# A change to a kernel

A Trainium2 kernel in raw Bass. Each change is traced through the code before it is run; then its result is given, and at the end why.

## The inputs

From the reference program:

~~~python
D_MODEL = 2048
BATCH = 1
SEQ = 256
DEPTH = 1
DEC_BATCH = 8
DEC_SEQ = 4
PAST_LEN = 1024
PAGE_SIZE = 128
HEAD_DIM = 64
D_MIX = D_MODEL
D_ATT = D_MIX // 4
D_SSD = D_MIX // 2
D_LRU = D_MIX - D_ATT - D_SSD
H_ATT = D_ATT // HEAD_DIM
H_SSD = D_SSD // HEAD_DIM
SSD_GROUPS = 2
SSD_STATE = 128
SSD_CHUNK = 128
CONV_W = 4
SSD_CONV_DIM = D_SSD + 2 * SSD_GROUPS * SSD_STATE
LRU_BLOCKS = D_LRU // HEAD_DIM
LRU_BW = D_LRU // LRU_BLOCKS
LRU_C = 8.0
D_FF = ((8 * D_MODEL // 3 + 127) // 128) * 128
Q_BLOCK = 128
RMS_EPS = 1e-6
IN_SIZES = (D_ATT, D_ATT, D_ATT, H_ATT, D_SSD, SSD_CONV_DIM, H_SSD, D_LRU, D_LRU)
N_IN = sum(IN_SIZES)
kernel_name = "hymba_fox_ssd_rglru_macaron_step"
F32 = jnp.float32
~~~

The reference program's inputs, by name, type and shape:

~~~text
x_prompt: float32 [1, 256, 2048]
x_sample: float32 [8, 4, 2048]
cache_k: float32 [1, 80, 128, 8, 64]
cache_v: float32 [1, 80, 128, 8, 64]
cache_logf: float32 [1, 80, 128, 8]
page_table: int32 [8, 8]
state_ssd: float32 [1, 8, 16, 64, 128]
state_ssd_conv: float32 [1, 8, 3, 1536]
state_lru: float32 [1, 8, 512]
state_lru_conv: float32 [1, 8, 3, 512]
ffn1_norm: float32 [1, 2048]
ffn1_w_gate: float32 [1, 2048, 5504]
ffn1_w_up: float32 [1, 2048, 5504]
ffn1_w_down: float32 [1, 5504, 2048]
mix_norm: float32 [1, 2048]
w_in: float32 [1, 2048, 5144]
fox_b_f: float32 [1, 8]
ssd_conv_w: float32 [1, 4, 1536]
ssd_conv_b: float32 [1, 1536]
ssd_dt_bias: float32 [1, 16]
ssd_a_log: float32 [1, 16]
ssd_d: float32 [1, 16]
ssd_norm: float32 [1, 1024]
lru_conv_w: float32 [1, 4, 512]
lru_conv_b: float32 [1, 512]
lru_w_a: float32 [1, 8, 64, 64]
lru_b_a: float32 [1, 512]
lru_w_x: float32 [1, 8, 64, 64]
lru_b_x: float32 [1, 512]
lru_lambda: float32 [1, 512]
w_out: float32 [1, 2048, 2048]
ffn2_norm: float32 [1, 2048]
ffn2_w_gate: float32 [1, 2048, 5504]
ffn2_w_up: float32 [1, 2048, 5504]
ffn2_w_down: float32 [1, 5504, 2048]
final_norm: float32 [2048]
~~~

## The kernel

This version passes the check below. Parts that the changes do not touch are left out, as marked.

~~~python
from contextlib import ExitStack
import numpy as np
import concourse.bass as bass
from concourse import mybir
F32 = mybir.dt.float32
F32R = mybir.dt.float32r
I32 = mybir.dt.int32
ACT = mybir.ActivationFunctionType
ALU = mybir.AluOpType
AX = mybir.AxisListType
P = 128
D = 2048
KT = D // P
NP_, ND, NT = 256, 8, 4
NS = ND * NT
N = NP_ + NS
DFF = 5504
FT = DFF // P
GROUPS = (15, 15, 13)
HG = max(GROUPS)
EPS = 1e-6
H_ATT, H_SSD, HD, ST = 8, 16, 64, 128
PAGE, PAGES = 128, 8
PAST = PAGE * PAGES
POOLP = 80
VRING = 4
SEGW = 3 * P + NS
CW = 4
HC = CW - 1
XBC, DSSD, DLRU = 1536, 1024, 512
XT_, LT_ = XBC // P, DLRU // P
LRU_C = 8.0
O_Q, O_K, O_V, O_F, O_Z = 0, 512, 1024, 1536, 1544
O_XBC, O_DT, O_G, O_U = 2568, 4104, 4120, 4632
BIG = 1.0e30
MIX = 1
IN_TILES, OUT_TILES = 41, 32
LOADS = 4
R_CW, R_CB, R_LW, R_LB, R_BA, R_BX, R_LAM, R_NRM = 0, 48, 60, 76, 80, 84, 88, 92
NPAR = 100
AT = {}
class Plan:
    def __init__(self, nc, at, end):
        self.nc, self.at, self.end = nc, at, end
    def __call__(self, name, shape, dtype=F32):
        size = 4 * int(np.prod(shape[1:]))
        t = self.nc.alloc_sbuf_tensor_at(name, list(shape), dtype, offset=self.at)
        AT[name] = self.at
        self.at += -(-size // 32) * 32
        assert self.at <= self.end, (name, self.at, self.end)
        return t
def build(nc, I, O):
    ctx = ExitStack()
    sems = {}
    def sem(name):
        if name not in sems:
            sems[name] = ctx.enter_context(nc.semaphore(name))
        return sems[name]
# ... lines 59 to 77 left out
    XAT = fixed.at
    xT = fixed("xT", [P, KT, N])
    ARENA = fixed.at
    ffn = Plan(nc, ARENA, SB1)
    h_hi = ffn("h_hi", [P, HG, N], F32R)
    h_lo = ffn("h_lo", [P, HG, N], F32R)
    sg = ffn("sg", [P, 2, N])
    hm = ffn("hm", [P, 2, N])
    fin = Plan(nc, ARENA, SB1)
    mix = Plan(nc, XAT, SB1)
    kpage = mix("kpage", [P, 4, 512])
    qblk = mix("qblk", [P, 4, 4, 32])
    vpage = mix("vpage", [P, VRING, 512])
    kts = mix("kts", [P, 2, 512])
    bias = mix("bias", [P, PAST])
    assert mix.at == AT["vpage"] + 2 * VRING * 2048
    vpages = Plan(nc, AT["vpage"], mix.at)("vpages", [P, 2 * VRING, 512])
    ps = mix("ps", [P, PAST + NS])
    att_o = ps[:, 0:512]
# ... lines 97 to 101 left out
    masks = mix("masks", [P, 2, NS])
    A1 = mix.at
    pid = mix("pid", [1, ND * PAGES], I32)
    lfo = mix("lfo", [P, 3, H_ATT])
# ... lines 106 to 109 left out
    sc48 = mix("sc48", [P, 3, N])
    nat = mix("nat", [P, 3, 144])
    nat_e = mix("nat_e", [P, 48])
    negc = mix("negc", [P, N])
# ... lines 114 to 133 left out
    LATE = mix.at
    xsT = mix("xsT", [P, 12, N])
    attT = mix("attT", [P, 4, N])
    uT = mix("uT", [P, 4, N])
    gT = mix("gT", [P, 4, N])
    pro = Plan(nc, LATE, SB1)
    xnat = pro("xnat", [P, 3, D])
    gnat = pro("gnat", [64, P])
    pnat = pro("pnat", [NPAR, P])
    early = Plan(nc, LATE, SB1)
    lfp = early("lfp", [64, PAGE, H_ATT])
    sfx = early("sfx", [64, H_ATT, PAGE + 1])
    later = early("later", [64, 64])
    hin = Plan(nc, AT["attT"], AT["gnat"])
    histn = hin("histn", [HC * ND, 16 * P])
    h0n = hin("h0n", [ND, DLRU])
    ep = Plan(nc, XAT, A1)
    lru_r = ep("lru_r", [P, 4, N])
    lru_i = ep("lru_i", [P, 4, N])
    assert ep.at <= AT["vpage"]
    ep = Plan(nc, ARENA, A1)
    xsn = ep("xsn", [P, 3, DSSD])
    bnat = ep("bnat", [P, 3, 256])
    cbm = ep("cbm", [P, 2, SEGW])
    zT = ep("zT", [P, 8, N])
    lst = ep("lst", [P, 4, 9])
    lseg = ep("lseg", [P, 2, SEGW])
    mseg = ep("mseg", [P, 2, SEGW])
    sst = ep("sst", [P, 2, 512])
    hout = Plan(nc, AT["vpage"], ARENA)("hout", [P, 2, 512])
    bexp = Plan(nc, AT["xn_hi"] + 4 * 4 * N, AT["xn_lo"])("bexp", [2 * NS, 2, ND, P])
    snew = Plan(nc, AT["sst"], A1)("snew", [P, 2, 512])
    def over(other, name, shape):
        return Plan(nc, AT[other], SB1)(name, shape)
    h0 = Plan(nc, AT["xn_lo"] + 4 * 4 * N, AT["ident"])("h0", [P, 4, 512])
    grs = over("lwa", "grs", [P, 3, 2, N])
    m_hi = Plan(nc, AT["lseg"], A1)("m_hi", [P, 8, N], F32R)
    m_lo = Plan(nc, AT["attT"], AT["gT"])("m_lo", [P, 8, N], F32R)
    h0t = over("gT", "h0t", [P, 2, 512])
    ys = over("uT", "ys", [P, 1024])
    lrs = over("lwa", "lrs", [P, 512])
    gsq = over("xsn", "gsq", [P, 2, NS])
    fin.at += 4 * KT * N
    yT = Plan(nc, AT["xn_hi"], AT["xn_lo"])("yT", [P, KT, N])
    ynat = fin("ynat", [P, 3, D])
    bank = [ctx.enter_context(nc.psum_tensor(f"bank{i}", [P, 512], F32)) for i in range(8)]
    STAT = 7
    seg, at = {}, 0
    for f in range(2):
        for g, n in enumerate(GROUPS):
            for what, m in (("up", 2 * n), ("down", KT)):
                seg[what, f, g] = at
                at += m
        if f == 0 and MIX:
            seg["in"], seg["out"] = at, at + IN_TILES
            at += IN_TILES + OUT_TILES
    FF0 = {(f, g): f * FT + sum(GROUPS[:g]) for f in range(2) for g in range(3)}
    XA0 = {(f, g): (f * 3 + g) * KT + f * MIX * OUT_TILES for f in range(2) for g in range(3)}
    XO0 = 3 * KT
    NORM = {"ffn1": (0, 0, 0), "mix": (1, XO0, 1), "ffn2": (1 + MIX, XA0[1, 0], 2), "final": (2 + MIX, XA0[1, 2] + KT, 3)}
    FN = [NORM["ffn1"][0], NORM["ffn2"][0]]
    def cols(w, k0, nk, c0, width=P):
        rows = w.rearrange("(k p) c -> p k c", p=P)
        return rows[:, k0:k0 + nk, bass.ds(c0, width)]
    def tile_ap(buf, slot, nk):
        return buf[:, slot, 0:nk * P]
    WG = [I["ffn1_w_gate"][0], I["ffn2_w_gate"][0]]
    WU = [I["ffn1_w_up"][0], I["ffn2_w_up"][0]]
    WD = [I["ffn1_w_down"][0], I["ffn2_w_down"][0]]
    IN0, OUT0 = seg["in"], seg["out"]
    T_Q, T_K, T_V, T_X, T_U, T_G, T_Z = 1, 5, 9, 13, 25, 29, 33
    IN_COL = [O_F] + [o + P * j for o, c in ((O_Q, 4), (O_K, 4), (O_V, 4), (O_XBC, 12), (O_U, 4), (O_G, 4), (O_Z, 8))
                      for j in range(c)]
    x_save = nc.dram_tensor("x_save", [P, KT, N], F32, kind="Internal").ap()
    suf_d = nc.dram_tensor("suf_d", [ND, H_ATT, PAST], F32, kind="Internal").ap()
    SC, CS, WDC = 0, 1, 2
    SR = slice(32, 48)
    SX = slice(NS, 2 * NS)
    def sampled(ap):
        return ap.rearrange("p (b t) -> p b t", t=NT)
    def strided(ap, at, *dims):
        return bass.AP(ap.tensor, ap.offset + at, [list(ap.ap[0])] + [list(d) for d in dims])
    def windows(ap, at):
        return strided(ap, at, (HC + NT, ND), (1, NT))
    STEPS = [("in", 0), ("in", 1), ("in", 2), ("gates", 0), ("in", 3), ("gates", 1), ("in", 4), ("gates", 2), ("in", 5)]
    STEPS += [("turn_gates",), ("in", 6), ("lam",), ("in", 7), ("suffix",)]
    STEPS += [("in", t) for t in range(8, T_X + 1)] + [("turn_kv",)]
    tiles = iter(range(T_X + 1, IN_TILES))
    def tile():
        return [("in", next(tiles))]
    for n in range(H_ATT + 2):
        STEPS += [("prompt", n)] + [("keys", n)] * (n < PAGES) + [("keys_end", 0)] * (n == PAGES) + [("max", 0)] * (n > PAGES) + tile()
    STEPS += [("probs", 0)]
    for n in range(PAGES):
        STEPS += [("values", n)] + [("scale", 0)] * (n == PAGES - 1) + [("keys", PAGES + n)] + tile()
    STEPS += [("merge_heads", 0), ("keys_end", 1)] + tile() + [("max", 1)] + tile() + [("probs", 1)]
    for what, pages in (("lru_gates", (8, 9)), ("lru_decay", (10,)), ("lru_scan", (11, 12)), ("lru_out", (13,))):
        STEPS += [(what,)] + [("values", n) for n in pages] + tile()
    STEPS += [("values", 14), ("values", 15), ("scale", 1)] + tile() + [("merge_heads", 1)]
    heads = iter(range(H_SSD + 2))
    def ssd(n):
        return [("ssd", next(heads)) for _ in range(n)]
    STEPS += [("turn_x", b) for b in range(3)] + [("scores",), ("hist", 0), ("hist", 1)] + tile()
    STEPS += [("hist", 2), ("hist", 3)] + ssd(2) + tile()
    STEPS += ssd(2) + [("in", IN_TILES), ("merge", 0)]
    outs = iter(range(KT))
    for n, h in enumerate(heads):
        STEPS += [("ssd", h)] + ([("out", next(outs))] if n % 2 == 0 else [])
    STEPS += [("decay_x",), ("out", next(outs)), ("state", 0), ("state", 1)]
    for u in range(2 * ND + 1):
        STEPS += [("unit", u)] + ([("out", next(outs))] if u in (2, 6, 10) else [])
        STEPS += [("gate_prompt", u // 2) if u % 2 == 0 else ("sum_prompt", u // 2)] * (u < 2 * ND)
    rest = [("out", n) for n in outs]
    STEPS += [("carry",)] + rest[0:1]
    for n in range(4):
        STEPS += [("groups", n)] + rest[1 + n:2 + n if n < 3 else None]
    JOB = {}
    for step in STEPS:
        what, i = step[0], step[-1]
        names = {"suffix": [("later",)], "turn_gates": [("nat",), ("dec",)],
                 "turn_kv": [(x, b) for b in range(3) for x in "kv"],
                 "keys": [("kt", u) for u in range(4 * i, 4 * i + 4)] if what == "keys" else [],
                 "probs": [("pt", i, q) for q in range(3)], "merge_heads": [("heads", i)],
                 "lru_gates": [(x, c) for c in range(4) for x in ("r", "i")],
                 "hist": [("hist", i)], "lru_out": [("lru_state",)],
                 "turn_x": [("x", i, 0), ("x", i, 1), ("b", i)], "scores": [("cb", 0), ("cb", 1)],
                 "state": [("state", i)], "carry": [("ys",)], "groups": [("mean",)] if i == 0 else []}.get(what, [])
        if what == "prompt":
            names = [("sc", i)] * (i < H_ATT) + [("p", i - 1)] * (1 <= i <= H_ATT) \
                + [("pv", i - 2)] * (i >= 2)
        if what == "ssd":
            names = [("acs", i)] * (i < H_SSD) + [("y", (i - 3) // 2)] * (i >= 3 and i % 2)
        if what == "unit":
            names = ([("ht", i)] if i < 2 * ND else []) + ([("up", i - 1)] if i else [])
        for name in names:
            JOB[name] = len(JOB)
    def page_of(u):
        return (u // 32 * 4 + u % 4) * PAGES + u % 32 // 4
    def key_slot(r):
        return kts[:, r, :] if r < 2 else kvn[:, r - 2, 0:512]
    def value_slot(u):
        w = u - 32
        if w < 0:
            return u % VRING, u // VRING + 1
        slot = w % (2 * VRING)
        return slot, w // (2 * VRING) + 1 + (32 // VRING if slot < VRING else 0)
    def in_bank(t):
        return bank[t % 2 if t else 4]
    def side(*name):
        return bank[5 + JOB[name] % 3]
    def claim(pe, *name):
        j = JOB[name]
        if j >= 3:
            pe.wait_ge(sem(f"side_read{j % 3}"), j // 3)
        return side(*name)
    def side_done(*name):
        return sem(f"side_done{JOB[name] % 3}")
    def side_read(*name):
        return sem(f"side_read{JOB[name] % 3}")
    def take(eng, *name):
        eng.wait_ge(side_done(*name), JOB[name] // 3 + 1)
        return side(*name)
    def copied(eng, *name):
        eng.wait_ge(side_read(*name), JOB[name] // 3 + 1)
    def h0_of(name, u):
        t = I[name] if name in I else O[name]
        return t[0, 4 * (u % 2):4 * (u % 2) + 4, u // 2 * 2:u // 2 * 2 + 2].rearrange("b e p n -> (e p) b n")
    def copies(ap, n):
        return ap.unsqueeze(1).to_broadcast([ap.shape[0], n, ap.shape[1]])
    def copied_rows(b):
        return P if b < 2 else 2 * NS
    def seg_slot(h):
        return mseg[:, h % 3, :] if h % 3 < 2 else mseg3[:]
    def spread(ap, n):
        return ap.unsqueeze(2).to_broadcast([ap.shape[0], ap.shape[1], n])
    def back(ap):
        step, n = ap.ap[-1]
        return bass.AP(ap.tensor, ap.offset + step * (n - 1), [list(d) for d in ap.ap[:-1]] + [[-step, n]])
    def rows_of(blk):
        return P if blk < 2 else NS
    def toks(blk):
        return slice(blk * P, blk * P + rows_of(blk))
    PAIRS = ((slice(0, NP_), 0, slice(0, NP_)), (slice(NP_, 3 * P), 1, slice(P, NP_)),
             (slice(3 * P, SEGW), 2, slice(NP_, N)))
    block = ctx.enter_context(nc.Block())
    @block.sync
    def _(sp):
# ... lines 321 to 323 left out
        def load(base, it4, j, src, nk):
            i = base + j + it4
            if not isinstance(i, int) or i >= LOADS:
                sp.wait_ge(sem("lo_done"), i - LOADS + 1)
            elif i == 1:
                sp.wait_ge(sem("x_loaded1"), 16)
            elif i:
                sp.wait_ge(sem(f"raw_ready{i - 1}"), 16)
            slot = (base + j) % LOADS
            sp.dma_start(tile_ap(wraw, slot, nk).rearrange("p (k c) -> p k c", k=nk), src)\
                .then_inc(sem(f"raw_ready{slot}"), 16)
        for f in range(2):
# ... lines 336 to 351 left out
            if f == 0 and MIX:
# ... lines 353 to 360 left out
                def load_out(part, it4, j):
                    slot = (OUT0 + j) % LOADS
                    sp.wait_ge(sem("lo_done"), it4 + (OUT0 + part * KT + j - LOADS + 1))
                    for a, q in enumerate(((0, 3), (1, 2))[part]):
                        sp.dma_start(wraw[:, slot, a * 512:(a + 1) * 512].rearrange("p (k c) -> p k c", k=4),
                                     wo[:, q, :, bass.ds(it4 * P + j * P, P)])\
                            .then_inc(sem(f"wo_half{slot}" if a else f"raw_ready{slot}"), 16)
                def load_mix(n):
                    if n < IN_TILES:
                        load(IN0, 0, n, cols(win, 0, KT, IN_COL[n], P), KT)
                    else:
                        n -= IN_TILES
                        load_out(n // KT, 0, n % KT)
                def load_page(buf, slot, name, u):
                    at = page_of(u)
                    page = sp.value_load(pid[0:1, at:at + 1], min_val=0, max_val=POOLP - 1)
                    sp.dma_start(buf[:, slot, :],
                                 I[name][0].rearrange("n s h d -> (n s) (h d)")[bass.ds(page * PAGE, PAGE), :])\
                        .then_inc(sem(f"{name}_loaded{slot}"), 16)
                def value_page_free(u):
                    w = u - 32
                    if 4 <= w < 8:
                        sp.wait_ge(sem("scores_read"), 2)
                    elif w >= 8:
                        sp.wait_ge(sem("vpage_used"), u - 2 * VRING + 1)
                    elif u >= VRING:
                        sp.wait_ge(sem("vpage_used"), u - VRING + 1)
                def load_h0(u):
                    sp.dma_start(h0[:, u % 4, :].rearrange("q (j n) -> q j n", j=4), h0_of("state_ssd", u))\
                        .then_inc(sem(f"h0_loaded{u % 4}"), 16)
                AHEAD = LOADS - 1
# ... lines 392 to 446 left out
        for q in range(2):
            sp.wait_ge(sem(f"hist_stored{q}"), 64)
            sp.wait_ge(sem(f"snew_stored{q}"), 16 * ND)
        sp.wait_ge(sem("lru_stored"), 16 * 2)
        sp.wait_ge(sem("state_stored"), 16 * 2)
    @block.gpsimd
    def _(pool):
# ... lines 454 to 502 left out
        def sum_square(n, k):
            pool.wait_ge(sem("squared"), n * KT + k + 1)
            if isinstance(k, int) and k == 0:
                if n:
                    pool.wait_ge(sem("stat_ready"), n)
                pool.tensor_copy(ssum[:], sq[:, 0, :]).then_inc(sem("summed"), 1)
            else:
                raise AssertionError
        def sum_rest(n, k, odd):
            pool.wait_ge(sem("squared"), n * KT + k + 1)
            pool.wait_ge(sem("summed"), n * KT + k)
            pool.tensor_tensor(ssum[:], ssum[:], sq[:, odd, :], ALU.add).then_inc(sem("summed"), 1)
        def sums(n):
            sum_square(n, 0)
            sum_rest(n, 1, 1)
            with pool.Fori(1, KT // 2) as it:
                sum_rest(n, it * 2, 0)
                sum_rest(n, it * 2 + 1, 1)
# ... lines 521 to 555 left out
        KO, VO = [O["k_prompt"][0, 0], O["k_sample"][0]], [O["v_prompt"][0, 0], O["v_sample"][0]]
        for step in STEPS:
# ... lines 558 to 588 left out
            elif what == "lru_out":
                copied(pool, "lru_state")
                pool.dma_start(O["lru_state_prompt"][0], lrs[0:1, :]).then_inc(sem("lru_stored"), 16)
                pool.dma_start(O["lru_state_sample"][0], lrs[1:1 + ND, :]).then_inc(sem("lru_stored"), 16)
            elif what == "state":
                copied(pool, "state", i)
                pool.dma_start(O["ssd_state_prompt"][0, 0, 8 * i:8 * i + 8].rearrange("(j e) p n -> (e p) j n", e=2),
                               sst[:, i, :].rearrange("q (j n) -> q j n", j=4)).then_inc(sem("state_stored"), 16)
            elif what == "ssd" and 1 <= i <= H_SSD:
                h = i - 1
# ... lines 599 to 609 left out
    def _(pe):
# ... lines 611 to 643 left out
        def stat(n):
            pe.wait_ge(sem("summed"), (n + 1) * KT)
            pe.matmul(bank[STAT][:, 0:N], ones[:], ssum[:], start=True, stop=True).then_inc(sem("stat_ready"), 1)
        def products(out, slot, k, nk, rhs_hi, rhs_lo):
            hi = whi[:, slot, k * P:(k + 1) * P]
            lo = wlo[:, slot, k * P:(k + 1) * P]
            pe.matmul(out, hi, rhs_hi, start=k == 0, stop=False)
            pe.matmul(out, lo, rhs_hi, start=False, stop=False)
            return pe.matmul(out, hi, rhs_lo, start=False, stop=k == nk - 1)
        def up_pair(f, base, it4, m, first_norm):
            for j in range(2):
                i = base + it4 + 2 * m + j
                pe.wait_ge(sem("lo_done"), i + 1)
                for k in range(KT):
                    if first_norm and j == 0:
                        pe.wait_ge(sem("xn_ready"), FN[f] * KT + k + 1)
                    last = products(bank[(base + 2 * m + j) % 4][:, 0:N], (base + j) % 2, k, KT,
                                    xn_hi[:, k, :], xn_lo[:, k, :])
                last.then_inc(sem("w_used"), 1)
                if first_norm and j == 1 - f:
                    stat(FN[f])
        def mix_tensor():
            def one_row(rows, r, n=P):
                return ident[rows, r:r + 1].to_broadcast([rows.stop - rows.start, n])
            def turn(out, src, n=P):
                return pe.transpose(out, src, ident[0:n, 0:n])
            def turn_copies(out, src, many, n=P):
                if many == 1:
                    return turn(out, src, n)
                for r in range(many):
                    m = pe.matmul(out[r * NS:(r + 1) * NS, :], src, ident[0:n, 0:n], start=True, stop=True)
                return m
            def in_tile(t):
                i = IN0 + t
                pe.wait_ge(sem("lo_done"), i + 1)
                if t >= 3:
                    pe.wait_ge(sem("in_taken"), t - 1)
                for k in range(KT):
                    if t == 0:
                        pe.wait_ge(sem("xn_ready"), KT + k + 1)
                    last = products(in_bank(t)[:, 0:N], i % 2, k, KT, xn_hi[:, k, :], xn_lo[:, k, :])
                last.then_inc(sem("w_used"), 1)
                if t == 0:
                    stat(1)
            def prompt_pv(h):
                to = claim(pe, "pv", h)[(h % 2) * HD:(h % 2 + 1) * HD, :]
                at = (h % 2) * 384
                v = slice(512 + h * HD, 512 + (h + 1) * HD)
                copied(pe, "p", h)
                pe.matmul(to[:, 0:P], kvn[:, 0, v], pts[:, at:at + P], start=True, stop=True)
                pe.matmul(to[:, P:NP_], kvn[:, 0, v], pts[:, at + P:at + NP_], start=True, stop=False)
                m = pe.matmul(to[:, P:NP_], kvn[:, 1, v], pts[:, at + NP_:at + 384], start=False, stop=True)
                m.then_inc(side_done("pv", h), 1)
# ... lines 697 to 739 left out
            for step in STEPS:
# ... lines 741 to 749 left out
                elif what == "turn_gates":
                    to = claim(pe, "nat")
                    pe.wait_ge(sem("decay_ready"), 1)
                    for b in range(3):
                        for pl in range(3):
                            src = sc48[0:48, pl, toks(b)]
                            turn_copies(to[:, b * 144 + pl * 48:b * 144 + pl * 48 + 48], src, 1 if b < 2 else 2, 48)
                    turn_copies(to[:, 432:480], e48[0:48, :], 4, 48).then_inc(side_done("nat"), 1)
                    to = claim(pe, "dec")
                    for j in range(8):
# ... lines 760 to 898 left out
                elif what == "state":
                    to = claim(pe, "state", i)
                    pe.wait_ge(sem("xw_ready"), 1)
                    for j in range(4):
                        c = 4 * i + j
                        for b in range(2):
                            m = pe.matmul(to[:, j * P:(j + 1) * P], xsn[:, b, c * P:(c + 1) * P], bnat[:, b, i * ST:(i + 1) * ST],
                                          start=b == 0, stop=b == 1)
                    m.then_inc(side_done("state", i), 1)
                elif what == "unit":
                    if i < 2 * ND:
# ... lines 910 to 914 left out
                    if i:
# ... lines 916 to 922 left out
                        for q in range(4):
                            m = pe.matmul(bank[2 + c // 4][NS * q:NS * (q + 1), c % 4 * P:(c % 4 + 1) * P],
                                          cpad[:, c // 4, b0 + q, :], h0t[:, u % 2, q * P:(q + 1) * P],
                                          start=b0 == 0, stop=b0 > 0)
                        m.then_inc(sem("h0t_used"), 1)
                elif what == "carry":
                    to = claim(pe, "ys")
# ... lines 930 to 937 left out
                        .then_inc(sem("prompt_mean"), 1)
# ... lines 939 to 1004 left out
    def _(act):
# ... lines 1006 to 1010 left out
        rows = ((R_CW, I["ssd_conv_w"][0].rearrange("w (c p) -> (w c) p", p=P)),
                (R_CB, I["ssd_conv_b"][0].rearrange("(c p) -> c p", p=P)),
                (R_LW, I["lru_conv_w"][0].rearrange("w (c p) -> (w c) p", p=P)),
                (R_LB, I["lru_conv_b"][0].rearrange("(c p) -> c p", p=P)),
                (R_BA, I["lru_b_a"][0].rearrange("(c p) -> c p", p=P)),
                (R_BX, I["lru_b_x"][0].rearrange("(c p) -> c p", p=P)),
                (R_LAM, I["lru_lambda"][0].rearrange("(c p) -> c p", p=P)),
                (R_NRM, I["ssd_norm"][0].rearrange("(c p) -> c p", p=P)))
        for r, src in rows:
            act.dma_start(pnat[r:r + src.shape[0], :], src).then_inc(sem("params_loaded"), 16)
        def square(n, k, odd, wait_pool):
            if wait_pool:
                act.wait_ge(sem("summed"), n * KT + k - 1)
            act.activation(sq[:, odd, :], xT[:, bass.ds(k, 1), :].rearrange("p o t -> p (o t)"), ACT.Square)\
                .then_inc(sem("squared"), 1)
        def hi(base, it4, j, nk):
            i = base + it4 + j
            slot = (base + j) % LOADS
            act.wait_ge(sem(f"raw_ready{slot}"), 16 * ((base + j) // LOADS + 1) + it4 * 4)
            if not isinstance(i, int) or i >= 2:
                act.wait_ge(sem("w_used"), i - 1)
            act.copy(tile_ap(whi, (base + j) % 2, nk), tile_ap(wraw, slot, nk)).then_inc(sem("hi_done"), 1)
# ... lines 1033 to 1041 left out
        def silu(ff, par):
            act.wait_ge(sem("scaled"), ff + 1)
            act.activation(sg[:, par, :], sg[:, par, :], ACT.Silu).then_inc(sem("silu_done"), 1)
        def root(n):
            act.wait_ge(sem("mean_ready"), n + 1)
            act.activation(rs[:, 1, :], rs[:, 0, :], ACT.Ln).then_inc(sem("root_step"), 1)
            act.wait_ge(sem("root_step"), 2 * n + 1)
            act.activation(rs[:, 1, :], rs[:, 1, :], ACT.Exp, scale=-0.5).then_inc(sem("root_step"), 1)
        def round_x(n, k):
            act.activation(xn_hi[:, bass.ds(k, 1), :].rearrange("p o t -> p (o t)"),
                           xT[:, bass.ds(k, 1), :].rearrange("p o t -> p (o t)"), ACT.Copy,
                           scale=gains[:, n, bass.ds(k, 1)]).then_inc(sem("xhi_ready"), 1)
        X_DONE = [0, XO0, XO0 + OUT_TILES, XA0[1, 2] + KT]
        def finish_x(n, k, odd, wait_pool):
            if wait_pool:
                act.wait_ge(sem("summed"), n * KT + k - 1)
            act.wait_ge(sem("x_added"), k + (X_DONE[n] - KT + 1))
            if n < 3:
                round_x(n, k)
            square(n, k, odd, False)
        def mix_scalar():
            def hi_mix(n):
                if n < IN_TILES:
                    hi(IN0, 0, n, KT)
                else:
                    n -= IN_TILES
                    act.wait_ge(sem(f"wo_half{(OUT0 + n) % LOADS}"), 16 * (n // 4 + 1))
                    hi(OUT0, 0, n, 8)
# ... lines 1070 to 1072 left out
            for step in STEPS:
# ... lines 1074 to 1106 left out
                elif what == "prompt":
                    if i < H_ATT:
                        act.wait_ge(sem("fox_max"), i + 1)
                        for b, c in enumerate((slice(0, P), slice(P, 384))):
                            w = ps[:, (i % 2) * 384 + c.start:(i % 2) * 384 + c.stop]
                            n = 2 * (i % 2) + b
# ... lines 1113 to 1170 left out
                elif what == "lru_out":
                    act.wait_ge(sem("in_taken"), T_Z)
                    act.activation(gT[:], gT[:], ACT.Gelu_apprx_tanh).then_inc(sem("g_ready"), 1)
                elif what == "merge":
                    act.wait_ge(sem("w_used"), IN0 + IN_TILES)
                    copied(act, "heads", 1)
                    act.copy(xn_hi[:, 0:4, :], attT[:]).then_inc(sem("m_rounded"), 1)
                    act.wait_ge(sem("lru_done"), 1)
                    act.copy(xn_hi[:, 12:16, :], gT[:]).then_inc(sem("m_rounded"), 1)
                elif what == "ssd":
                    if i < H_SSD:
                        copied(act, "acs", i)
                        w, s = lseg[:, i % 2, 0:3 * P], lseg[0:NS, i % 2, 3 * P:]
                        act.activation(w, w, ACT.Exp)
                        act.activation(s, s, ACT.Exp).then_inc(sem("lseg_exp"), 1)
                elif what == "out":
                    hi_mix(IN_TILES + i + 1)
                elif what == "state":
                    src = take(act, "state", i)
                    act.copy(sst[:, i, :], src[:, :]).then_inc(side_read("state", i), 1)
                elif what == "unit" and i < 2 * ND:
                    src = take(act, "ht", i)
                    if i >= 2:
                        act.wait_ge(sem("h0t_used"), i - 1)
                    act.copy(h0t[:, i % 2, :], src[:, :]).then_inc(side_read("ht", i), 1)
                elif what == "gate_prompt":
                    act.wait_ge(sem("gated_y"), i + 1)
                    act.activation(zT[:, i, 0:NP_], xsT[:, i, 0:NP_], ACT.Square).then_inc(sem("y_squared"), 1)
                elif what == "carry":
                    act.wait_ge(sem("gated_y"), 9)
                    act.activation(zT[:, :, NP_:N], xsT[:, 0:8, NP_:N], ACT.Square).then_inc(sem("y_squared"), 1)
                elif step == ("groups", 0):
                    copied(act, "mean")
                    act.activation(grs[:, 1], grs[:, 0], ACT.Ln).then_inc(sem("groot_step"), 1)
                    act.wait_ge(sem("groot_step"), 1)
                    act.activation(grs[:, 1], grs[:, 1], ACT.Exp, scale=-0.5).then_inc(sem("groot_step"), 1)
                elif step == ("groups", 2):
                    for q in range(2):
                        act.wait_ge(sem(f"snew_stored{q}"), 16 * ND)
# ... lines 1210 to 1272 left out
        for kg in range(4):
            for b in range(3):
                t = 3 * kg + b
                if t % 2:
                    rows = P if b < 2 else NS
                    act.wait_ge(sem("y_turned"), t + 1)
                    act.wait_ge(sem("newton"), 16)
                    act.activation(ynat[0:rows, b, kg * 512:(kg + 1) * 512], bank[t % 7][0:rows, :], ACT.Copy,
                                   scale=rs[0:rows, 2, b:b + 1]).then_inc(sem("y_ready2"), 1)
    @block.vector
    def _(dve):
# ... lines 1284 to 1306 left out
        def scale_y(k, added):
            dve.wait_ge(sem("x_added"), added)
            dve.tensor_scalar(yT[:, bass.ds(k, 1), :].rearrange("p o t -> p (o t)"),
                              xT[:, bass.ds(k, 1), :].rearrange("p o t -> p (o t)"), gains[:, 3, bass.ds(k, 1)], None,
                              ALU.mult).then_inc(sem("y_gained"), 1)
        def split_x(n, k):
            dve.wait_ge(sem("xhi_ready"), n * KT + k + 1)
            dve.scalar_tensor_tensor(out=xn_lo[:, bass.ds(k, 1), :].rearrange("p o t -> p (o t)"),
                                     in0=xT[:, bass.ds(k, 1), :].rearrange("p o t -> p (o t)"),
                                     scalar=gains[:, n, bass.ds(k, 1)],
                                     in1=xn_hi[:, bass.ds(k, 1), :].rearrange("p o t -> p (o t)").bitcast(F32),
                                     op0=ALU.mult, op1=ALU.subtract).then_inc(sem("xn_ready"), 1)
        def lo(base, it4, j, nk):
            i = base + it4 + j
            dve.wait_ge(sem("hi_done"), i + 1)
            s = (base + j) % 2
            dve.tensor_tensor(tile_ap(wlo, s, nk), tile_ap(wraw, (base + j) % LOADS, nk),
                              tile_ap(whi, s, nk).bitcast(F32), ALU.subtract).then_inc(sem("lo_done"), 1)
        def pre(i, bk, ff, par):
            dve.wait_ge(sem("w_used"), i + 1)
            if not isinstance(ff, int) or ff >= 2:
                dve.wait_ge(sem("gated"), ff - 1)
            dve.tensor_tensor(sg[:, par, :], bank[bk][:, 0:N], rs[:, 2, :], ALU.mult).then_inc(sem("scaled"), 1)
# ... lines 1330 to 1344 left out
        def add_x(i, bk, n_add, before, k, scale):
            dve.wait_ge(sem("w_used"), i + 1)
            if before is not None:
                dve.wait_ge(sem("x_added"), before)
            xk = xT[:, bass.ds(k, 1), :].rearrange("p o t -> p (o t)")
            dve.scalar_tensor_tensor(out=xk, in0=bank[bk][:, 0:N], scalar=scale, in1=xk, op0=ALU.mult,
                                     op1=ALU.add).then_inc(sem("x_added"), 1)
        class Chain:
            n = 0
            def __call__(self, instruction):
                instruction.then_inc(sem("chain"), 1)
                self.n += 1
                dve.wait_ge(sem("chain"), self.n)
        chain = Chain()
        def absolute(e, v):
            dve.scalar_tensor_tensor(out=e, in0=v, scalar=-1.0, in1=v, op0=ALU.mult, op1=ALU.max)\
                .then_inc(sem("abs_ready"), 1)
        def softplus(v, e, s, p, q, nth):
            softplus_start(e, s, p, q, nth)
            softplus_end(v, s, p, q)
        def softplus_start(e, s, p, q, nth):
            dve.wait_ge(sem("exp_ready"), nth)
            chain(dve.tensor_scalar(s, e, 2.0, None, ALU.add))
            chain(dve.reciprocal(s, s))
            chain(dve.tensor_tensor(s, s, e, ALU.mult))
            chain(dve.tensor_tensor(p, s, s, ALU.mult))
            chain(dve.tensor_scalar(q, p, 1.0 / 17, None, ALU.mult))
        def softplus_end(v, s, p, q):
            for c in range(15, 1, -2):
                chain(dve.scalar_tensor_tensor(out=q, in0=q, scalar=1.0 / c, in1=p, op0=ALU.add, op1=ALU.mult))
            chain(dve.scalar_tensor_tensor(out=q, in0=q, scalar=1.0, in1=s, op0=ALU.add, op1=ALU.mult))
            chain(dve.tensor_scalar(v, v, 0.0, None, ALU.max))
            chain(dve.scalar_tensor_tensor(out=v, in0=q, scalar=2.0, in1=v, op0=ALU.mult, op1=ALU.add))
# ... lines 1378 to 1383 left out
        def keep_histories():
            dve.wait_ge(sem("hist_turned"), 1)
            dve.tensor_copy(params[:], bank[6][:, 0:NPAR])
            dve.tensor_copy(histT[:].rearrange("p c h -> p (c h)"), bank[4][:, 0:384])
            dve.tensor_copy(h0T[:].rearrange("p c b -> p (c b)"), bank[4][:, 384:416])
            dve.tensor_copy(masks[:].rearrange("p g (b t) -> p (g b) t", t=NT),
                            bank[4][:, 416:420].unsqueeze(1).to_broadcast([P, 2 * ND, NT])).then_inc(sem("masks_step"), 1)
        def out_add(n, part):
            dve.wait_ge(sem("w_used"), OUT0 + part * KT + n + 1)
            if part:
                dve.wait_ge(sem("x_added"), XO0 + n + 1)
            elif n == 0:
                dve.wait_ge(sem("x_back"), 16)
            dve.tensor_tensor(xT[:, n, :], xT[:, n, :], bank[n % 2][:, 0:N], ALU.add).then_inc(sem("x_added"), 1)
        def mix_vector():
# ... lines 1399 to 1448 left out
            def lo_mix(n):
                if n < IN_TILES:
                    lo(IN0, 0, n, KT)
                else:
                    lo(OUT0, 0, n - IN_TILES, 8)
# ... lines 1454 to 1457 left out
            for step in STEPS:
# ... lines 1459 to 1479 left out
                elif what == "lam":
# ... lines 1481 to 1483 left out
                    chain(dve.tensor_scalar(lam[:, 0, :], lam[:, 0, :], LRU_C, None, ALU.mult))
                    dve.tensor_scalar(lam[:, 2, :], lam[:, 0, :], -1.0, None, ALU.mult).then_inc(sem("lam_ready"), 1)
                elif step == ("gates", 0):
                    dve.wait_ge(sem("in_taken"), 1)
# ... lines 1488 to 1491 left out
                elif what == "gates":
# ... lines 1493 to 1497 left out
                    dve.tensor_tensor(sampled(wd[:, NP_:N]), strided(cs, NP_ + NT - 1, (NT, ND), (0, NT)),
                                      sampled(cs[:, NP_:N]), ALU.subtract).then_inc(sem("sums_ready"), 1)
                    dve.tensor_scalar(negc[0:72, :], cs, -1.0, None, ALU.mult).then_inc(sem("negc_ready"), 1)
                    dve.wait_ge(sem("tables_ready"), 1)
                    dve.tensor_copy(cshl[SR, :], cs[SR, :]).then_inc(sem("cshl_ready"), 1)
# ... lines 1503 to 1505 left out
                elif what == "turn_gates":
# ... lines 1507 to 1511 left out
                    dve.tensor_copy(nat_e[:], src[:, 432:480])
                    dve.tensor_copy(nat[0:2 * NS, 2, :], src[0:2 * NS, 288:432]).then_inc(side_read("nat"), 1)
                    src = take(dve, "dec")
                    dve.tensor_copy(dec[:].rearrange("p j b -> p (j b)"), src[:, 0:64]).then_inc(side_read("dec"), 1)
# ... lines 1516 to 1560 left out
                elif what == "max":
# ... lines 1562 to 1565 left out
                    for c in range(2):
                        cs = slice(c * 512, (c + 1) * 512)
                        dve.tensor_tensor(ps[:, cs], bank[2 + c][:, :], bias[:, cs], ALU.add)
                    dve.tensor_tensor(ps[:, PAST:PAST + NS], bank[4][:, 0:NS], masks[:, i, :], ALU.add)\
# ... lines 1570 to 1575 left out
                elif what == "scale":
                    dve.wait_ge(sem("sample_pv"), i + 1)
                    dve.tensor_scalar(att_o, bank[4][:, :], rr[:, 0:1], None, ALU.mult).then_inc(sem("att_o_ready"), 1)
                elif what == "merge_heads":
                    src = take(dve, "heads", i)
                    for e in range(2):
                        half = slice(e * HD, (e + 1) * HD)
                        m = dve.tensor_copy(strided(attT[half], NP_ + 16 * i, (N, 4), (NT, 4), (1, NT)),
                                            strided(src[half, :], NT * e, (P + 2 * NT, 4), (32, 4), (1, NT)))
# ... lines 1585 to 1611 left out
                elif what == "lru_out":
# ... lines 1613 to 1615 left out
                    dve.wait_ge(sem("g_ready"), 1)
                    dve.tensor_tensor(gT[:], gT[:], lru_r[:], ALU.mult).then_inc(sem("lru_done"), 1)
                elif what == "turn_x":
                    n = copied_rows(i)
                    for half in range(2):
                        src = take(dve, "x", i, half)
                        dve.tensor_tensor(xsn[0:n, i, half * 512:(half + 1) * 512].rearrange("p (h c) -> p h c", c=HD),
                                          src[0:n, :].rearrange("p (h c) -> p h c", c=HD),
                                          spread(nat[0:n, i, 32 + 8 * half:40 + 8 * half], HD), ALU.mult)\
                            .then_inc(side_read("x", i, half), 1)
                    src = take(dve, "b", i)
                    dve.tensor_copy(bnat[0:n, i, :], src[0:n, 0:256]).then_inc(side_read("b", i), 1)
                elif what == "scores":
                    dve.tensor_copy(strided(cpad[:], 0, (ND * NS, 2), (NS + NT, ND), (1, NT)),
                                    strided(xsT[:, 10, :], NP_, (N, 2), (NT, ND), (1, NT)))
                    for g in range(2):
                        src = take(dve, "cb", g)
                        dve.tensor_tensor(cbm[:, g, 0:3 * P], src[:, 0:3 * P], tri[:], ALU.mult)
                        dve.tensor_tensor(cbm[0:NS, g, 3 * P:], src[0:NS, 3 * P:SEGW], tris[0:NS, :], ALU.mult)\
                            .then_inc(side_read("cb", g), 1)
                elif what == "merge":
# ... lines 1637 to 1639 left out
                    dve.wait_ge(sem("m_rounded"), 2)
                    dve.tensor_tensor(xn_lo[:, 12:16, :], gT[:], xn_hi[:, 12:16, :].bitcast(F32), ALU.subtract)\
                        .then_inc(sem("merged"), 4)
                elif what == "ssd":
                    if i < H_SSD:
                        src = take(dve, "acs", i)
                        if i >= 2:
                            dve.wait_ge(sem("mseg_ready"), i - 1)
                        for cs, kb, q in PAIRS:
                            n = rows_of(kb)
                            m = dve.tensor_scalar(lseg[0:n, i % 2, cs], src[0:n, q], nat[0:n, kb, 48 + 32 + i:48 + 33 + i], 0.0,
                                                  ALU.subtract, ALU.min)
                        m.then_inc(side_read("acs", i), 1)
                    if i >= 3 and i % 2:
                        j = (i - 3) // 2
                        src = take(dve, "y", j)
                        dve.scalar_tensor_tensor(out=xsT[:, j, :], in0=xsT[:, j, :], scalar=dcol[:, j:j + 1],
                                                 in1=src[:, 0:N], op0=ALU.mult, op1=ALU.add).then_inc(side_read("y", j), 1)
                elif what == "out":
                    if i:
                        out_add(i - 1, 0)
                    lo_mix(IN_TILES + i + 1)
                elif what == "decay_x":
                    for b, rows in ((0, slice(0, P)), (1, slice(0, P)), (2, SX)):
                        xv = xsn[rows, b, :].rearrange("p (h c) -> p h c", c=HD)
                        m = dve.tensor_tensor(xv, xv, spread(nat[rows, b, 96 + 32:96 + 48], HD), ALU.mult)
                    m.then_inc(sem("xw_ready"), 1)
                    for g in range(2):
                        dve.tensor_tensor(bexp[SX, g, :, :], copies(bnat[SX, 2, g * ST:(g + 1) * ST], ND),
                                          spread(bmask[SX, :], ST), ALU.mult).then_inc(sem("bexp_ready"), 1)
                elif what == "unit":
                    if i:
                        u = i - 1
                        src = take(dve, "up", u)
                        if u >= 2:
                            dve.wait_ge(sem(f"snew_stored{u % 2}"), 16 * (u // 2))
                        else:
                            dve.wait_ge(sem("state_stored"), 32)
                        for j in range(4):
                            cs = slice(j * P, (j + 1) * P)
                            m = dve.scalar_tensor_tensor(out=snew[:, u % 2, cs], in0=h0[:, u % 4, cs],
                                                         scalar=dec[:, u // 2, 4 * (u % 2) + j:4 * (u % 2) + j + 1],
                                                         in1=src[:, cs],
                                                         op0=ALU.mult, op1=ALU.add)
                        m.then_inc(side_read("up", u), 1)
                elif what == "carry":
                    dve.wait_ge(sem("h0t_used"), 2 * ND)
                    for g in range(2):
                        dve.tensor_tensor(ys[:, g * 512:(g + 1) * 512].rearrange("p (h c) -> p h c", c=HD),
                                          bank[2 + g][:, :].rearrange("p (h c) -> p h c", c=HD),
                                          spread(nat_e[:, 32 + 8 * g:40 + 8 * g], HD), ALU.mult).then_inc(sem("ys_ready"), 1)
                    src = take(dve, "ys")
                    dve.tensor_tensor(xsT[:, 0:8, NP_:N], xsT[:, 0:8, NP_:N],
                                      src[:, 0:8 * NS].rearrange("p (j t) -> p j t", t=NS), ALU.add)\
                        .then_inc(side_read("ys"), 1)
                    copied(dve, "ys")
                    dve.tensor_tensor(xsT[:, 0:8, NP_:N], xsT[:, 0:8, NP_:N], zT[:, :, NP_:N], ALU.mult)\
                        .then_inc(sem("gated_y"), 1)
                    dve.wait_ge(sem("y_squared"), 9)
                    dve.tensor_reduce(gsq[:], zT[:, :, NP_:N].rearrange("p (g j) t -> p g t j", g=2), AX.X, ALU.add)\
                        .then_inc(sem("gsq_ready"), 1)
                elif what == "gate_prompt":
                    if i == 0:
                        dve.wait_ge(sem("z_silu"), 2)
                    dve.tensor_tensor(xsT[:, i, 0:NP_], xsT[:, i, 0:NP_], zT[:, i, 0:NP_], ALU.mult)\
                        .then_inc(sem("gated_y"), 1)
                elif step == ("groups", 0):
                    v, y, z = (grs[:, c] for c in range(3))
                    dve.wait_ge(sem("prompt_mean"), 8)
                    dve.tensor_scalar(v[:, :, 0:NP_], bank[4][:, :].rearrange("p (g t) -> p g t", g=2), 1.0 / 512, EPS,
                                      ALU.mult, ALU.add)
                    src = take(dve, "mean")
                    dve.tensor_scalar(v[:, :, NP_:N], src[:, 0:2 * NS].rearrange("p (g t) -> p g t", g=2), 1.0 / 512, EPS,
                                      ALU.mult, ALU.add).then_inc(side_read("mean"), 1)
                elif step == ("groups", 1):
                    dve.wait_ge(sem("groot_step"), 2)
                    chain(dve.tensor_tensor(z, y, y, ALU.mult))
                    chain(dve.tensor_tensor(z, z, v, ALU.mult))
                    chain(dve.tensor_scalar(z, z, -0.5, 1.5, ALU.mult, ALU.add))
                    chain(dve.tensor_tensor(z, z, y, ALU.mult))
                elif step == ("groups", 2):
                    for g in range(2):
                        for j in range(4 * g, 4 * g + 4):
                            m = dve.scalar_tensor_tensor(out=zT[:, j, :], in0=xsT[:, j, :],
                                                         scalar=params[:, R_NRM + j:R_NRM + j + 1], in1=z[:, g, :],
                                                         op0=ALU.mult, op1=ALU.mult)
                        m.then_inc(sem("yn_done"), 1)
                elif step == ("groups", 3):
                    for g in range(2):
                        dve.wait_ge(sem("m_rounded"), g + 3)
# ... lines 1730 to 1744 left out
        for f in range(2):
# ... lines 1746 to 1751 left out
            for g, n in enumerate(GROUPS):
                base, ff0, xa0 = seg["up", f, g], FF0[f, g], XA0[f, g]
                for m in range(3):
# ... lines 1755 to 1759 left out
                    elif g:
                        add_x(i - 1, (i - 1) % 4, 0, xa0 - KT if xa0 - KT > 0 else None, KT - 1, 0.5)
                    elif f:
                        out_add(KT - 1, 1)
# ... lines 1764 to 1791 left out
                for j in range(4):
# ... lines 1793 to 1795 left out
                    else:
                        add_x(base + j - 1, (base + j - 1) % 4, 0, xa0 - KT + j if g or f else None, j - 1, 0.5)
                        if g == 2:
                            if f:
# ... lines 1800 to 1824 left out
_OUTS = {
# ... lines 1826 to 1833 left out
_INS = ["x_prompt", "x_sample", "cache_k", "cache_v", "cache_logf", "page_table", "state_ssd", "state_ssd_conv",
# ... lines 1835 to 1838 left out
def kernel(**inputs):
    import concourse.bacc as _bacc
    from concourse.bass_utils import run_bass_kernel_spmd as _run
    nc = _bacc.Bacc("TRN2", target_bir_lowering=False, num_devices=1, dynamic_dma_scratch_size=4096)
    arrays = {k: np.ascontiguousarray(inputs[k]) for k in _INS}
    I = {k: nc.dram_tensor(k, a.shape, mybir.dt.from_np(a.dtype), kind="ExternalInput").ap() for k, a in arrays.items()}
    O = {k: nc.dram_tensor("out_" + k, shape, F32, kind="ExternalOutput").ap() for k, shape in _OUTS.items()}
    build(nc, I, O)
    r = _run(nc, [arrays], core_ids=[0])
    return tuple(r.results[0]["out_" + k] for k in _OUTS)
~~~

## The check

Each version is built for the chip and then run in the instruction-level simulator with its race detector on. The run must end, and the outputs must be finite and agree with the reference within bounds. A version can fail by a data race, a semaphore race, a deadlock, NaN or inf, wrong values, a read of memory that it has not written, or a refusal by the build. The simulator fills memory that was never written with NaN and refuses most reads of bytes that still belong to an earlier tile. The race detector takes semaphore waits and drains, with what follows from them, as order. Queue order serves between TensorE's matmuls and transposes, except in the row-tile case below; on another engine it does not order a compute instruction's write after an earlier compute instruction's read, whatever the distance. It also counts as data races, when nothing orders them, two engines on one PSUM bank and 32-partition quadrant, reads included; two matmuls from different row tiles of one tiling mode into one bank and quadrant; and two Pool instructions in which different Q7 cores both read or both write the same 16 partitions, the cores being counted from each operand's start partition. A wait on an engine's compute instruction covers its earlier compute instructions. Most reads of SBUF or PSUM bytes last written under another tensor's name are refused, padding included.

## Change 1, to the kernel above

~~~diff
--- before.py
+++ after.py
@@ -159,10 +159,9 @@
     lst = ep("lst", [P, 4, 9])
     lseg = ep("lseg", [P, 2, SEGW])
     mseg = ep("mseg", [P, 2, SEGW])
-    sst = ep("sst", [P, 2, 512])
+    snew = ep("snew", [P, 2, 512])
     hout = Plan(nc, AT["vpage"], ARENA)("hout", [P, 2, 512])
     bexp = Plan(nc, AT["xn_hi"] + 4 * 4 * N, AT["xn_lo"])("bexp", [2 * NS, 2, ND, P])
-    snew = Plan(nc, AT["sst"], A1)("snew", [P, 2, 512])
     def over(other, name, shape):
         return Plan(nc, AT[other], SB1)(name, shape)
     h0 = Plan(nc, AT["xn_lo"] + 4 * 4 * N, AT["ident"])("h0", [P, 4, 512])
@@ -170,9 +169,10 @@
     m_hi = Plan(nc, AT["lseg"], A1)("m_hi", [P, 8, N], F32R)
     m_lo = Plan(nc, AT["attT"], AT["gT"])("m_lo", [P, 8, N], F32R)
     h0t = over("gT", "h0t", [P, 2, 512])
+    sst = over("gT", "sst", [P, 2, 512])
     ys = over("uT", "ys", [P, 1024])
     lrs = over("lwa", "lrs", [P, 512])
-    gsq = over("xsn", "gsq", [P, 2, NS])
+    gsq = over("cbm", "gsq", [P, 2, NS])
     fin.at += 4 * KT * N
     yT = Plan(nc, AT["xn_hi"], AT["xn_lo"])("yT", [P, KT, N])
     ynat = fin("ynat", [P, 3, D])
@@ -237,16 +237,18 @@
     STEPS += [("hist", 2), ("hist", 3)] + ssd(2) + tile()
     STEPS += ssd(2) + [("in", IN_TILES), ("merge", 0)]
     outs = iter(range(KT))
+    units = iter(range(2 * ND + 1))
+    def out(n=1):
+        return [("out", next(outs)) for _ in range(n)]
+    STEPS += [("decay_s",)]
     for n, h in enumerate(heads):
-        STEPS += [("ssd", h)] + ([("out", next(outs))] if n % 2 == 0 else [])
-    STEPS += [("decay_x",), ("out", next(outs)), ("state", 0), ("state", 1)]
-    for u in range(2 * ND + 1):
-        STEPS += [("unit", u)] + ([("out", next(outs))] if u in (2, 6, 10) else [])
-        STEPS += [("gate_prompt", u // 2) if u % 2 == 0 else ("sum_prompt", u // 2)] * (u < 2 * ND)
-    rest = [("out", n) for n in outs]
-    STEPS += [("carry",)] + rest[0:1]
-    for n in range(4):
-        STEPS += [("groups", n)] + rest[1 + n:2 + n if n < 3 else None]
+        j, odd = h // 2 - 2, h % 2
+        STEPS += [("ssd", h), ("unit", next(units)), ("sum_prompt" if odd else "gate_prompt", j)]
+        STEPS += out() if n % 3 != 2 else []
+    for u, more in zip(units, ([("gate_prompt", 7)], [("sum_prompt", 7)] + out(), [])):
+        STEPS += [("unit", u)] + more
+    STEPS += [("carry",)] + out() + [("groups", 0), ("decay_x",)] + out() + [("groups", 1)] + out() + [("groups", 2)] + out()
+    STEPS += [("state", 0), ("state", 1), ("groups", 3)] + out()
     JOB = {}
     for step in STEPS:
         what, i = step[0], step[-1]
@@ -1187,6 +1189,7 @@
                     hi_mix(IN_TILES + i + 1)
                 elif what == "state":
                     src = take(act, "state", i)
+                    act.wait_ge(sem("h0t_used"), 2 * ND)
                     act.copy(sst[:, i, :], src[:, :]).then_inc(side_read("state", i), 1)
                 elif what == "unit" and i < 2 * ND:
                     src = take(act, "ht", i)
@@ -1660,10 +1663,13 @@
                         out_add(i - 1, 0)
                     lo_mix(IN_TILES + i + 1)
                 elif what == "decay_x":
-                    for b, rows in ((0, slice(0, P)), (1, slice(0, P)), (2, SX)):
-                        xv = xsn[rows, b, :].rearrange("p (h c) -> p h c", c=HD)
-                        m = dve.tensor_tensor(xv, xv, spread(nat[rows, b, 96 + 32:96 + 48], HD), ALU.mult)
+                    for b in range(2):
+                        xv = xsn[:, b, :].rearrange("p (h c) -> p h c", c=HD)
+                        m = dve.tensor_tensor(xv, xv, spread(nat[:, b, 96 + 32:96 + 48], HD), ALU.mult)
                     m.then_inc(sem("xw_ready"), 1)
+                elif what == "decay_s":
+                    xv = xsn[SX, 2, :].rearrange("p (h c) -> p h c", c=HD)
+                    dve.tensor_tensor(xv, xv, spread(nat[SX, 2, 96 + 32:96 + 48], HD), ALU.mult)
                     for g in range(2):
                         dve.tensor_tensor(bexp[SX, g, :, :], copies(bnat[SX, 2, g * ST:(g + 1) * ST], ND),
                                           spread(bmask[SX, :], ST), ALU.mult).then_inc(sem("bexp_ready"), 1)
@@ -1673,8 +1679,6 @@
                         src = take(dve, "up", u)
                         if u >= 2:
                             dve.wait_ge(sem(f"snew_stored{u % 2}"), 16 * (u // 2))
-                        else:
-                            dve.wait_ge(sem("state_stored"), 32)
                         for j in range(4):
                             cs = slice(j * P, (j + 1) * P)
                             m = dve.scalar_tensor_tensor(out=snew[:, u % 2, cs], in0=h0[:, u % 4, cs],
@@ -1706,6 +1710,7 @@
                 elif step == ("groups", 0):
                     v, y, z = (grs[:, c] for c in range(3))
                     dve.wait_ge(sem("prompt_mean"), 8)
+                    dve.wait_ge(sem("lru_stored"), 32)
                     dve.tensor_scalar(v[:, :, 0:NP_], bank[4][:, :].rearrange("p (g t) -> p g t", g=2), 1.0 / 512, EPS,
                                       ALU.mult, ALU.add)
                     src = take(dve, "mean")
~~~

### Trace

1. The hunks, in order.
   - `snew` takes the `ep` slot of `sst`: [P, 2, 512], 4096 bytes.
   - `sst` moves over `gT`, onto the bytes of `h0t`. `gsq` moves from `xsn` to `cbm`.
   - STEPS: units and gate/sum steps move between the `ssd` steps. `decay_s` is new, and `decay_x` and `state` come late.
   - ACT `state` gains a wait on `h0t_used` 16.
   - `decay_x` keeps blocks 0 and 1. `decay_s` takes rows SX of block 2 and `bexp`.
   - DVE `unit` loses its wait on `state_stored` 32.
   - DVE `groups` 0 gains a wait on `lru_stored` 32.

2. Counting the steps. Four heads are taken before the loop, so h runs 4..17 and n runs 0..13. Units 0..13 are used there, with j = 0,0,1,1,..,6,6. `n % 3 != 2` holds for 10 values of n, which gives outs 0..9. The zip takes units 14, 15, 16 with gate 7, sum 7 and out 10. The tail has five `out()` calls, for outs 11..15. That is 16 outs and 17 units, and no iterator runs dry. The tail outs stand where they stood before: after carry and after each group.

3. Step parsing. `("decay_s",)` makes i a string, as `("decay_x",)` already does. The JOB table does arithmetic on i only for `keys`, or under guards on `what` for `prompt`, `ssd` and `unit`. It builds.

4. Is y_j complete before gate j rewrites `xsT[:, j, 0:NP_]` on the same engine?
   - For y1 at ssd 5 with job k: ht1 is k+1, up0 is k+2 and acs6 is k+3. `claim` of acs6 waits for the `side_read` of y1, and DVE takes acs6 before gate 1. Ordered.
   - For y6: ssd 16 has no acs, so ht12 is k+3 and up11 is k+4. DVE takes up11 before gate 6, after PE passed the ht12 claim.
   - For y7: ht14 is k+3, and up13 is taken before gate 7.
   - For y0: ht0 is k+2 and acs5 is k+3, which is too late for gate 0. Gate 0 waits `z_silu` 2. Tile 40 is the last z tile, taken at `("in", IN_TILES)`, after DVE's ssd 3. A silu of the full `zT` must follow that take, and so y0. The silu and take_in lines are left out, so this link rests on the dataflow.

5. `decay_s` writes `bexp` in tiles 4..11 of `xn_hi`: 4608 + 8192 = 12800 bytes, ending inside tile 11. Could PE still be reading these for the in tiles? DVE's `merge` waits `m_rounded` 2, and ACT gives that only after `act.wait_ge(sem("w_used"), IN0 + IN_TILES)`. Out tiles use `xn_hi` 0:4 and 12:16, so nothing there is lost.

6. Does scaling `xsn[SX, 2]` before ssd 4 spoil later heads? `copied_rows(2)` is 64. Rows 0..31 serve the sample block of 32 tokens and rows 32..63 are its copy. The printed sample tables in `ssd` use `rows_of(2)` = 32 rows from 0. The y lines are partly left out, but the layout keeps the copy for the units. Blocks 0 and 1 wait for `decay_x`, after DVE has taken y7, so no head reads scaled prompt rows.

7. The PE unit reads `xsn` SX and `bexp`. Formerly PE had also passed `xw_ready` in `state`. `bexp_ready` is incremented after the `xv` write on DVE, so a wait on it covers that write too. The PE lines that wait are left out. The printed `state` branch does not contain that wait.

8. ACT now writes `h0t` over `gT` in unit 0, soon after DVE's merge reads `gT`. Does anything order the two? The claim of ht0 covers only acs3, which is before merge. However, ACT's own ssd 4 runs `copied(act, "acs", 4)`. DVE increments that after its merge reads, and a wait covers earlier instructions. ACT's own `gT` copy into `xn_hi` has `m_rounded`, on which DVE's merge waits before it. This closes the race.

9. `sst` and `h0t` share bytes. PE increments `h0t_used` for u = 0..15, so 16 means every `h0t` read is over before the `sst` write. `sst` is then read by Pool's DMA after `copied(pool, "state", i)`, under its own name. `m_lo` ends at `AT["gT"]`, and SP waits for `state_stored` 32 at the end. The `ffn` buffers end 39168 bytes past ARENA and `ynat` 43008 bytes past it, while `gT` starts at least 38816 + 23040 bytes past it.

10. The removed `state_stored` wait protected `snew` from `sst` on shared bytes. They are now apart. `m_hi` runs 9216 bytes from `lseg`, so it reaches 2560 bytes into `snew`. ACT `groups` 2 waits both `snew_stored` at 128 before that. For u >= 2 DVE still waits on the store of u-2. The attention buffers formerly on those bytes are unnamed in the printed lines, but DVE has taken `heads` 1 long before.

11. `gsq` in `cbm`: Pool's last `cbm` use feeds mseg 15, PE uses that for y7, and DVE takes y7 before carry. It is 256 bytes of 3328. Leaving `xsn` is required, since `state` still reads blocks 0 and 1 there after carry.

12. `grs` lies over `lwa`, as `lrs` does. With the state wait gone, the new `lru_stored` 32 stands before the first `grs` write. Two DMAs of 16 give exactly 32.

13. Can the side banks lock up? Job order is step order. An even step claims acs, ht, up and an odd step acs, y, ht, up, each waiting for the reader three jobs back. DVE's acs i waits `mseg_ready` i-1, from an earlier step. ACT unit i waits `h0t_used` i-1, given by PE's unit i-1. A PE claim of y one step early would wait on an ht not yet issued. The JOB table names y at odd i, where both heads are ready under three mseg slots. The ssd_y claim is left out.

14. Banks: units accumulate in 2 and 3, sums in 4, outs in 0 and 1, and jobs in 5..7. A late `state` job may sit in bank 7, where `stat` writes for ffn2. PE waits `summed`, fed by ACT squares issued after ACT's state copy, so that read is covered. The Trainium skill says that engines collide per bank and quadrant; the claims and these waits keep them apart.

15. Semaphore counts: `gated_y` is 8 gates then carry, so 9 still holds, and `y_squared` follows it. `prompt_mean` 8 comes before `groups` 0. `xw_ready` comes once, from `decay_x`, before PE's `state`.

16. No fault is established. The riskiest new access is ACT's early `h0t` write over `gT`, closed by `copied(act, "acs", i)`. What remains open are the unseen lines: the claim of y, the `h0` loads and the place of the z silu. The forecast is that the version passes.

Verdict before the run: it passes the check (chance of passing: 80 in 100).

### Result

The version passed the check. It also gave the right result on a Trainium2 chip.

## Why change 1 passed

A near version failed with a data race:

~~~text
RaceCondition: Single-core race (core 0)
WRITE(grs_139) without proper synchronization with prior op READ(lrs_145) that updates lru_stored to 16, but this WRITE only waited on lru_stored >= 0. The prior op is SDMA packets on SWDGE queue 0 (qPoolDynamic) engines 0,1,2,3,4,5,6,7,8,9,10,11,12,13,14,15 (#99 on engine 0).
Prior Instruction I-4220 :  PL DMACopy wait:S[side_read1]>=38 out=[dt.float32@out_lru_state_prompt_set:[[32, 16], [1, 1], [1, 32]]] in=[dt.float32@lrs_145_set:[[512, 1], [32, 16], [1, 32]]] queue=qPoolDynamic mode=Copy oob_is_err=True cce_op=AluOpType.bypass single_packet=False ant_dge_precooked=False  update:S[lru_stored]+=16
[cut]
~~~

From that version to this one:

~~~diff
--- before.py
+++ after.py
@@ -173,5 +173,5 @@
     ys = over("uT", "ys", [P, 1024])
     lrs = over("lwa", "lrs", [P, 512])
-    gsq = over("xsn", "gsq", [P, 2, NS])
+    gsq = over("cbm", "gsq", [P, 2, NS])
     fin.at += 4 * KT * N
     yT = Plan(nc, AT["xn_hi"], AT["xn_lo"])("yT", [P, KT, N])
@@ -1711,4 +1711,5 @@
                     v, y, z = (grs[:, c] for c in range(3))
                     dve.wait_ge(sem("prompt_mean"), 8)
+                    dve.wait_ge(sem("lru_stored"), 32)
                     dve.tensor_scalar(v[:, :, 0:NP_], bank[4][:, :].rearrange("p (g t) -> p g t", g=2), 1.0 / 512, EPS,
                                       ALU.mult, ALU.add)
~~~

The easiest place to break was `lwa`. Both `lrs` and `grs` start at its address, and `v`, the first 2304 bytes of `grs`, covers the 2048 bytes of `lrs`. Pool's two `lru_out` DMAs read `lrs`. DVE writes `v` at `groups` 0.

In the kernel before the change, the printed order came from `dve.wait_ge(sem("state_stored"), 32)` in `unit`. Pool issued the state stores after the `lru_out` stores on the same queue. The DMA page of the Trainium skill says that all 16 engines post a SWDGE completion and that each increment lands only after that engine's earlier writes, so the earlier reads were over too. The change removes that wait and moves `state` behind `groups` 0.

`dve.wait_ge(sem("lru_stored"), 32)` restores the order directly: two DMAs of 16 make 32. The near version lacks this line. Its message names WRITE `grs_139` against READ `lrs_145`, the DMA to `out_lru_state_prompt`, and says that the write waited only on `lru_stored >= 0`. The cut message does not show the writing instruction; likely it is the first `tensor_scalar` into `v`.

The rule, from the DMA page and the message, is that a compute instruction's write over a DMA's source must be ordered after that DMA: here by a wait for its full completion count, or for a later count that covers it.

The trace in hindsight. The forecast was right. Step 12 decided it: `grs` and `lrs` share `lwa`, the state wait is gone, and two DMAs of 16 meet the new wait for 32. The near version's race confirms that step.

Step 13 is false in "An even step claims acs, ht, up and an odd step acs, y, ht, up": step 4 has no up, since unit 0 gives none, and steps 16 and 17 have no acs, since `H_SSD` is 16. Its sentence on a y claim one step early holds for y2 to y6 only: three jobs before y1 is acs4, and three before y7 is up10. Its conclusion stands.

Steps 4, 6, 7, 11 and 13 rested partly on left-out lines: the z silu and take, the y tables, the PE waits in `unit`, Pool's `cbm` use and the y claim. The pass settles these for the detector's run, including the absence of deadlock. The correct chip output agrees but does not prove each order.

To carry over. When a reordering removes a semaphore wait, list every earlier DMA on the same queue that the wait also covered. For each one whose source bytes are rewritten later, check that the writer is still ordered after that DMA, for instance by a wait for its full count, or for a later count that covers it.
